# A change to a kernel

A Trainium2 kernel in raw Bass. Each change is traced through the code before it is run; then its result is given, and at the end why.

## The inputs

From the reference program:

~~~python
D_MODEL = 1024
BATCH = 1
SEQ = 256
DEPTH = 1
PLE_DIM = 256
SGU_CHUNK = 128
SGU_GROUPS = 8
SGU_WIDTH = D_MODEL
SGU_GROUP_DIM = SGU_WIDTH // SGU_GROUPS
ATT_HEADS = 16
HEAD_DIM = 64
ATT_WIDTH = ATT_HEADS * HEAD_DIM
MOBA_BLOCK = 256
MOBA_TOPK = 3
Q_CHUNK = 64
REL_BUCKETS = 32
REL_MAX_DIST = 1024
D_FF = 4 * D_MODEL
EPS = 1e-6
SPLITS = (SGU_WIDTH, SGU_WIDTH, ATT_WIDTH, ATT_WIDTH, ATT_WIDTH, D_MODEL, D_MODEL)
IN_COLS = sum(SPLITS)
_gather_blocks = jax.vmap(jax.vmap(lambda blocks, idx: blocks[idx]))
SSD_HEAD_DIM = 64
D_SSD = D_MODEL
SSD_HEADS = D_SSD // SSD_HEAD_DIM
SSD_GROUPS = 2
SSD_STATE = 128
CONV_K = 4
SSD_CHUNK = 128
CONV_CH = D_SSD + 2 * SSD_GROUPS * SSD_STATE
ATTN_HEAD_DIM = 64
D_ATTN = D_MODEL
ATTN_Q_HEADS = D_ATTN // ATTN_HEAD_DIM
ATTN_KV_HEADS = 2
Q_PER_KV = ATTN_Q_HEADS // ATTN_KV_HEADS
D_KV = ATTN_KV_HEADS * ATTN_HEAD_DIM
WINDOW = 128
ATTN_SCALE = ATTN_HEAD_DIM ** -0.5
D_MIX = D_SSD + D_ATTN
MOE_GROUPS = 8
TOP_K = 2
def setup_inputs(seed=0):
    out = dict(first_inputs(seed))
    for name, value in second_inputs(seed + 1).items():
        if name != "x":
            out[name + "_2"] = value
    return out
def setup_inputs(seed=0):
    import zlib
    import numpy as np
    out = dict(_drawn_inputs(seed))
    spreads = {}
    factors = {'ln_v_g': 3.988,
     'ln_v_b': 6.666,
     'norm_ple_g': 5.083,
     'conv_b_2': 2.727,
     'd_skip_2': 6.491,
     'ssd_norm_2': 3.778,
     'attn_sinks_2': 5.111,
     'attn_norm_2': 2.793,
     'norm_ffn_2': 4.178,
     'norm_final_2': 2.818}
    for name, (base, spread) in spreads.items():
        noise = np.random.default_rng([zlib.crc32(name.encode()), seed]).standard_normal(out[name].shape)
        drawn = base * np.exp(spread * noise) if base else spread * noise
        out[name] = __import__('jax').numpy.asarray(drawn.astype(out[name].dtype))
    for name, factor in factors.items():
        out[name] = (out[name] * factor).astype(out[name].dtype)
    return out
~~~

## The kernel

This version passes the check below. Parts that the changes do not touch are left out, as marked.

~~~python
from contextlib import ExitStack
import math
import numpy as np
import concourse.bass as bass
from concourse import mybir
F32 = mybir.dt.float32
F32R = mybir.dt.float32r
I32 = mybir.dt.int32
ALU = mybir.AluOpType
ACT = mybir.ActivationFunctionType
AX_X = mybir.AxisListType.X
P = 128
D = 1024
S = 256
MT = S // P
KT = D // P
HEADS, DH = 16, 64
# ... lines 18 to 23 left out
CT = 12
# ... lines 25 to 35 left out
Q_SCALE = DH ** -0.5
# ... lines 37 to 48 left out
for _name, _n in (("norm_mix_g", 8), ("norm_ffn_g", 8), ("norm_ple_g", 8), ("norm_mix_2", 8),
                  ("conv_w", TAPS * CT), ("conv_b", CT), ("ssd_norm", 8), ("attn_norm", 8), ("norm_ffn_2", 8)):
# ... lines 51 to 59 left out
    return users[-1] if users else None
def program(nc, x_in, p_in, norm_mix_g, w_in, w_sgu, b_sgu, ln_v_g, ln_v_b, rel_bias, w_out, norm_ffn_g,
            w_ff1, w_ff2, norm_ple_g, w_ple_gate, w_ple_proj, norm_final_g, norm_mix_2, w_in_2, conv_w,
# ... lines 63 to 68 stand in the diff
        if kind in ("u", "v", "q", "k", "va", "ga", "gb"):
            at = ["u", "v", "q", "k", "va", "ga", "gb"].index(kind) * D
            return columns(w_in, at + 512 * j, 512)
# ... lines 72 to 82 left out
    with ExitStack() as ctx:
        def sb(name, shape, dt=F32):
            return ctx.enter_context(nc.sbuf_tensor(name, shape, dt))
        def sem(name):
            return ctx.enter_context(nc.semaphore(name))
# ... lines 88 to 107 left out
        soft = sb("soft", [P, 2, 384])
        softT = sb("softT", [P, 2, 384])
        cols = sb("cols", [P, NROWS + KT])
        ident = sb("ident", [P, P])
        upper = sb("upper", [P, P])
# ... lines 113 to 119 left out
        stats = sb("stats", [P, 16])
# ... lines 121 to 123 left out
        heads4 = sb("heads4", [P, 4, HEADS])
# ... lines 125 to 131 left out
        def area(n, k=1):
            return areas[:, n:n + k, :].rearrange("p a n -> p (a n)")
        def rows_area(n):
            return area(n).rearrange("p (m c) -> p m c", m=MT)
        def cols_area(n, tiles=KT):
            return area(n, tiles * S // 2048).rearrange("p (k t) -> p k t", k=tiles)
        xn = rows_area(9)
        v_rows, uT, qT, kT, va, sgaT, sgbT = (rows_area(0), cols_area(1), cols_area(2), cols_area(3),
# ... lines 140 to 146 stand in the diff
        small_rows, final_rows = area(5)[0:NROWS, 0:P], area(5)[0:KT, P:2 * P]
        ln_vecs = rows_area(4)
        hid = area(9)
        final_g = area(8)[:, 0:D]
        xg = rows_area(7)
        p_rows = area(8)[:, 1024:1536].rearrange("p (m c) -> p m c", m=MT)
        pT_hi, pT_lo = hid_hi[:, 0:2, :], hid_lo[:, 0:2, :]
        p_proj = rows_area(9)
        gate_rows = rows_area(5)
        q2T, xraw, xc, sz = (cols_area(0), area(1, 2)[:, 0:CT * (S + TAPS - 1)].rearrange("p (c t) -> p c t", c=CT),
                             area(3, 2)[:, 0:CT * S].rearrange("p (c t) -> p c t", c=CT), rows_area(5))
        scale_row = area(6)[:, 0:S]
        xtok, xdt, y, att = rows_area(6), rows_area(7), rows_area(8), rows_area(9)
        k2T = area(4)[:, 1024:1536].rearrange("p (g t) -> p g t", g=2)
# ... lines 161 to 167 stand in the diff
        dts = dts_all[:, :].rearrange("p (n m h) -> p n m h", n=16, m=MT)
        t_all = rows_area(1)
        gains = rows_area(5)
        routerw = area(4)[:, 512:512 + KT * (EG + NE)].rearrange("p (k n) -> p k n", k=KT)
# ... lines 172 to 174 left out
        logits = area(3)[:, 0:144].rearrange("p (m e) -> p m e", m=MT)
        one_hot = area(3)[:, 1100:1100 + 768].rearrange("p (n m e) -> p n m e", n=6, m=MT)
        marks, above_b, ones_b = (area(3)[:, 1100 + 128 * n:1100 + 128 * n + 64].bitcast(mybir.dt.bfloat16) for n in range(3))
        marks = marks.rearrange("p (m e) -> p m e", m=MT)
        def routing(at, *dims):
# ... lines 180 to 182 left out
            return area(3)[:, at:at + n].rearrange(spec, m=MT, **dict(zip(letters, dims)))
# ... lines 184 to 189 left out
        banks = [four_banks[b // 4][:, b % 4, :] for b in range(8)]
# ... lines 191 to 203 left out
        squares, mean_ready, root_ready, rstd_ready = sem("squares"), sem("mean_ready"), sem("root_ready"), sem("rstd_ready")
# ... lines 205 to 209 left out
        scored, scores_taken, peak_ready, probs_ready = sem("scored"), sem("scores_taken"), sem("peak_ready"), sem("probs_ready")
# ... lines 211 to 217 left out
        w_exp, conv_ready, xc_ready, pads_zero = sem("w_exp"), sem("conv_ready"), sem("xc_ready"), sem("pads_zero")
        x_turned, xtok_a, xtok_d, xdt_ready = sem("x_turned"), sem("xtok_by_scalar"), sem("xtok_by_vector"), sem("xdt_ready")
        sums_ready, cb_ready = sem("sums_ready"), sem("cb_ready")
# ... lines 221 to 227 stand in the diff
        t_made, t_rounded, t_ready, routed, route_max, route_exp, marks_ready, ranks_made, marks_done = (
            sem("t_made"), sem("t_rounded"), sem("t_ready"), sem("routed"), sem("route_max"), sem("route_exp"), sem("marks_ready"), sem("ranks_made"), sem("marks_done"))
# ... lines 230 to 234 left out
        gate_kept, flags_made, logits_kept = sem("gate_kept"), sem("flags_made"), sem("logits_kept")
        left_made, half_projected, half_added = sem("left_made"), sem("half_projected"), sem("half_added")
# ... lines 237 to 243 stand in the diff
        out_ready = sem("out_ready")
        half_downed, half_scattered, row_scattered, out_by_scalar = (sem("half_downed"), sem("half_scattered"), sem("row_scattered"),
# ... lines 246 to 251 left out
            def link(ins):
                count[0] += 1
                ins.then_inc(step, 1)
                eng.wait_ge(step, count[0])
# ... lines 256 to 261 left out
        def pieces(q):
# ... lines 263 to 267 left out
            return [(source[:, :, DH * g:DH * g + DH].unsqueeze(2).to_broadcast([P, at, 2, DH]), twice(hi, g), twice(lo, g))
# ... lines 269 to 273 left out
        def expert_panel(w, e, odd):
            s = {"up": 0, "down": 2, "gate": 4}[w] + e
            place = area(6 + 2 * e, 2) if w == "gate" and not odd else slots[:, s, :]
            return place.rearrange("p (k n) -> p k n", k=4 if w == "down" else 8)
        TURNS = [(xn, "norm_mix_g"), (None, None), (x, "norm_ffn_g"), (x, "norm_ple_g"),
                 (x, "norm_mix_2"), (att, "attn_norm"), (y, "ssd_norm"), (x, "norm_ffn_2")]
# ... lines 280 to 284 left out
        FIRST, SECOND = pair_of(AT["z", 0]), pair_of(AT["z", 1])
# ... lines 286 to 321 left out
        def _(sp):
            sp.dma_start(x[:, :, :], x_in[0].rearrange("(m p) c -> p m c", p=P)).then_inc(x_loaded, 16)
            for q in range(2 * NP):
# ... lines 325 to 332 left out
                if q == 1:
                    sp.dma_start(table[0:BUCKETS, :], rel_bias).then_inc(table_loaded, 16)
                    sp.dma_start(area(6)[0:BUCKETS + 1, 0:LINE], bucket_of_line).then_inc(table_loaded, 16)
                    sp.dma_start(w_s, w_sgu[0].rearrange("g t s -> t g s")).then_inc(ws_loaded, 16)
                if q == 3:
                    sp.dma_start(ln_vecs[:, 0, :], ln_v_g.to_broadcast([P, D])).then_inc(ln_loaded, 16)
                    sp.dma_start(ln_vecs[:, 1, :], ln_v_b.to_broadcast([P, D])).then_inc(ln_loaded, 16)
                    sp.dma_start(b_row.rearrange("p g t -> p (g t)"),
                                 b_sgu.rearrange("a g t -> a (g t)").to_broadcast([P, D])).then_inc(ln_loaded, 16)
                if q == 11:
                    for n, v in enumerate((dt_bias, a_log, d_skip, attn_sinks)):
                        sp.dma_start(heads4[:, n, :], v.to_broadcast([P, HEADS])).then_inc(heads_loaded, 16)
# ... lines 345 to 405 left out
        def _(pool):
# ... lines 407 to 409 left out
            for made in (upper[:, :], above[:, :], one[:, :], ones[:, :]):
# ... lines 411 to 413 left out
            nc.gpsimd.affine_select(out=upper[:, :], in_=upper[:, :], compare_op=ALU.is_ge, fill=0.0, base=0,
# ... lines 415 to 427 left out
            pool.dma_start(line_dram, soft[0:HEADS, :, :].rearrange("p a b -> p (a b)")[:, 0:LINE]).then_inc(line_stored, 16)
            pool.wait_ge(line_stored, 16)
            pool.wait_ge(sgu_mixed, 4)
            pool.dma_start(bias, bass.AP(line_dram.tensor, 0, [[1, P], [LINE, HEADS], [1, S]])).then_inc(bias_loaded, 16)
            pool.wait_ge(scores_taken, HEADS)
            pool.dma_start(final_g, norm_final_g.rearrange("(a n) -> a n", a=1).to_broadcast([P, D])).then_inc(final_loaded, 16)
            pool.dma_start(p_rows, p_in[0, 0].rearrange("(m p) c -> p m c", p=P)).then_inc(p_loaded, 16)
            for half in range(2):
# ... lines 436 to 439 left out
                nc.gpsimd.tensor_tensor(xg[:, :, at], x[:, :, at], final_g[:, at].unsqueeze(1).to_broadcast([P, MT, 512]),
# ... lines 441 to 446 left out
            pool.wait_ge(row_ready, 1)
            for j in range(3):
# ... lines 449 to 454 stand in the diff
            pool.dma_start(routerw[:, :, 0:EG], columns(w_router_group, 0, EG)).then_inc(router_loaded, 16)
            pool.dma_start(routerw[:, :, EG:], columns(w_router_expert, 0, NE)).then_inc(router_loaded, 16)
# ... lines 457 to 468 left out
        def _(act):
            link = linker(act, act_step)
            act_ = nc.scalar.activation
            def sum_squares(src, n, squared, first=0):
                for i in range(D // n):
                    part = slice(n * i, n * i + n)
                    last = act_(squared[:, 0, part], src[:, 0, part], ACT.Square,
                                accum_out=stats[:, first + i:first + i + 1])
                last.then_inc(squares, 1)
# ... lines 478 to 484 left out
            def norm_x(ready, count, squared):
                load_roots()
                act.wait_ge(ready, count)
                sum_squares(x, D, squared)
                norm(None, MT)
                act.wait_ge(rstd_ready, norms[0])
            def turn(t, places=range(4)):
                _, gain = TURNS[t]
                for b in places:
# ... lines 494 to 508 left out
            def empty(kind, j):
                p = AT[kind, j]
                act.wait_ge(panel_done, p + 1)
                for b, engine in enumerate(EMPTIED_BY[kind]):
# ... lines 513 to 528 left out
                    elif kind in ("q", "k", "q2"):
                        dst = {"q": qT, "k": kT, "q2": q2T}[kind][:, 4 * j + 2 * b:4 * j + 2 * b + 2, :]
                        ins = act_(dst.rearrange("p k t -> p (k t)"), bank[:, :], ACT.Copy,
                                   scale=1.0 if kind == "k" else Q_SCALE)
# ... lines 533 to 555 left out
            def head_exp(n):
                b, sign = n % 2, 1.0 if n < HEADS else -1.0
                late, early = blocks(n)
                act.wait_ge(peak_ready if n < HEADS else scores_taken, n + 1)
                act_(soft[:, b, late], soft[:, b, late], ACT.Exp, bias=peak[:, n % 4, 0:1], scale=sign,
                     accum_out=head_sum[:, n % 4, 0:1])
                last = act_(soft[:, b, early], soft[:, b, early], ACT.Exp, bias=peak[:, n % 4, 1:2], scale=sign,
                            accum_out=head_sum[:, n % 4, 1:2])
# ... lines 564 to 566 left out
            def pair_turned(j):
# ... lines 568 to 570 left out
                act_(softT_flat[:, 0:512], banks[6][:, :], ACT.Copy).then_inc(softT_ready, 1)
                act_(softT_flat[:, 512:768], banks[7][:, 0:S], ACT.Copy).then_inc(softT_ready, 1)
            def round_merged(n, first, last_one, groups):
                act.wait_ge(merged, n)
                act_(merged_hi[:, first:last_one, :], sgbT[:, first:last_one, :], ACT.Copy, scale=0.5).then_inc(hT_a, groups)
            def head_turned(n):
# ... lines 577 to 579 left out
                act_(softT[:, n % 2, :], banks[6 + n % 2][:, 0:384], ACT.Copy).then_inc(softT_ready, 1)
            def head_scaled(n):
# ... lines 582 to 585 left out
                act_(att[:, 1, DH * h:DH * h + DH], bank[:, 448:512], ACT.Copy, scale=head_sum[:, n % 4, 2:3]).then_inc(heads_kept, 1)
# ... lines 587 to 594 left out
            act_(xn[:, 1, :], x[:, 1, :], ACT.Copy, scale=stats[:, 9:10]).then_inc(xn_a, 1)
# ... lines 596 to 689 left out
            act_(dts[:, 2], dts[:, 1], ACT.Exp, scale=-1.0).then_inc(dt_exp, 1)
            act.wait_ge(heads_loaded, 64)
            act_(heads4[:, 1, :], heads4[:, 1, :], ACT.Exp).then_inc(w_exp, 1)
            act.wait_ge(dt_in, 2)
            act_(dts[:, 4], dts[:, 3], ACT.Ln).then_inc(dt_log, 1)
# ... lines 695 to 697 left out
            for step in range(HEADS):
# ... lines 699 to 703 left out
                if step == 3:
                    act.wait_ge(sums_ready, 1)
                    act_(dts[:, 8], dts[:, 6], ACT.Exp)
                    act_(dts[:, 9, 0], dts[:, 7, 0], ACT.Exp).then_inc(end_exp, 1)
# ... lines 708 to 711 left out
            def conv_silu(j):
                act.wait_ge(conv_ready, 4 * j + 4)
# ... lines 714 to 723 left out
            for b in (1, 3):
                act.wait_ge(x_turned, b + 1)
                act_(xtok[:, b // 2, 512:1024], x_turn_bank(b)[:, :], ACT.Copy).then_inc(xtok_a, 1)
# ... lines 727 to 762 stand in the diff
            act.wait_ge(mean_ready, norms[0])
            act_(stats[:, 4:6], stats[:, 4:6], ACT.Sqrt).then_inc(root_ready, 1)
            act.wait_ge(rstd_ready, norms[0])
            for m, g in ((0, 0), (0, 1), (1, 0)):
                act.wait_ge(y_gated, m + 1)
                part = slice(512 * g, 512 * g + 512)
                last = act_(xtok[:, m, part], y[:, m, part], ACT.Square, accum_out=stats[:, 2 * m + g:2 * m + g + 1])
            last.then_inc(squares, 1)
# ... lines 771 to 777 left out
            for half in range(2):
                turn(T_FFN2, (2 * half + 1,))
                for m in range(MT):
                    part = slice(512 * half, 512 * half + 512)
                    last = act_(rows_area(2)[:, m, part], x[:, m, part], ACT.Square,
                                accum_out=stats[:, 2 * half + m:2 * half + m + 1])
            last.then_inc(squares, 1)
            norm(T_FFN2, MT)
            act.wait_ge(rstd_ready, norms[0])
            for m in range(MT):
                last = act_(diagonals[:, m, :], ident[:, :], ACT.Copy, scale=stats[:, 8 + m:9 + m])
            last.then_inc(t_rounded, 1)
            for m in range(MT):
                act.wait_ge(t_made, 3 + m)
                act_(t_hi[:, m, :], t_all[:, m, :], ACT.Copy, scale=stats[:, 8 + m:9 + m]).then_inc(t_rounded, 1)
# ... lines 793 to 796 left out
            act_(step_exp, steps, ACT.Exp)
            act_(group_exp, from_top, ACT.Exp).then_inc(route_exp, 1)
# ... lines 799 to 801 left out
            def experts(couple, odd, first=False, last=False):
# ... lines 803 to 815 left out
                act_(gates_seen[:, :], banks[3][:, 0:S], ACT.Copy, accum_out=gate_of_slot).then_inc(gate_kept, 1)
# ... lines 817 to 819 left out
                for half in range(2):
# ... lines 821 to 825 left out
                    act_(to, banks[half][:, :], ACT.Copy, scale=gate_of_slot).then_inc(ye_a, 1)
# ... lines 827 to 853 left out
            act_(area(6)[:, 1024:1536], banks[7][:, :], ACT.Square, accum_out=stats[:, 3:4]).then_inc(squares, 1)
            norm(None, MT)
            act.wait_ge(rstd_ready, norms[0])
            for m in range(MT):
                act.wait_ge(half_gained, m + 1)
                act_(xn[:, m, 0:512], xn[:, m, 0:512], ACT.Copy, scale=stats[:, 8 + m:9 + m]).then_inc(out_by_scalar, 1)
# ... lines 860 to 862 left out
        def _(pe):
            mm, turn_tile = nc.tensor.matmul, nc.tensor.transpose
# ... lines 865 to 938 left out
            def score_pair(j):
                if j:
                    pe.wait_ge(scores_taken, 2 * j)
# ... lines 942 to 944 left out
                for e in range(2):
                    mm(banks[4 + e][:, 0:P], qT[rows[e], j, 0:P], kT[rows[e], j, 0:P], start=True, stop=True).then_inc(scored, 1)
# ... lines 947 to 971 left out
            def values(n, v, c0):
# ... lines 973 to 976 left out
                mm(bank[:, 448:512], softT[:, b, 128:256], v[:, 1, c0:c0 + DH], start=False, stop=True).then_inc(heads_out, 1)
# ... lines 978 to 1104 left out
            for m in range(MT):
                last = mm(banks[5][:, P * m:P * m + P], mix_scale[:, m:m + 1].to_broadcast([P, P]), ident[:, :], start=True, stop=True)
# ... lines 1107 to 1125 left out
                                   w, (every, k, slice(2 * P, 3 * P)), k == 0, k == KT - 1)
            last.then_inc(panel_done, 1)
            a = dts[:, 5]
            pe.wait_ge(dt_ready, 1)
            for m in range(MT):
                mm(banks[7][:, HEADS * m:HEADS * m + HEADS], upper[:, :], a[:, m, :], start=True, stop=True)
            mm(banks[7][:, 32:48], ones[:, :], a[:, 0, :], start=True, stop=True).then_inc(small_made, 1)
            banks_empty(p)
            def score_pair_2(j):
                pe.wait_ge(scores_taken, HEADS + 2 * j)
                rows = [slice(DH * e, DH * e + DH) for e in range(2)]
                for e in range(2):
                    mm(banks[4 + e][:, 0:S], q2T[rows[e], j, P:S], k2T[rows[e], j // 4, :], start=True, stop=True)
                for e in range(2):
                    mm(banks[4 + e][:, S:384], q2T[rows[e], j, 0:P], k2T[rows[e], j // 4, 0:P], start=True, stop=True)\
                        .then_inc(scored, 1)
            for step in range(HEADS):
# ... lines 1143 to 1145 left out
                if step == 2:
                    pe.wait_ge(sums_ready, 1)
                if step >= 1:
                    turn_probs(HEADS + step - 1)
                if step >= 2:
                    values(HEADS + step - 2, v2, DH * ((step - 2) // 8))
            turn_probs(2 * HEADS - 1)
            values(2 * HEADS - 2, v2, DH)
# ... lines 1154 to 1156 left out
            values(2 * HEADS - 1, v2, DH)
# ... lines 1158 to 1170 left out
            pe.wait_ge(scores_taken, 2 * HEADS)
            for m in range(MT):
                for g in range(SSD_G):
                    last = mm(banks[5][:, 256 * m + P * g:256 * m + P * g + P], xc[:, 8 + g, P * m:P * m + P],
# ... lines 1175 to 1190 left out
            pe.wait_ge(xtok_d, 2)
            pe.wait_ge(xtok_a, 2)
# ... lines 1193 to 1195 left out
            def diagonal(m):
                pe.wait_ge(xdt_ready, 1)
                if m:
                    pe.wait_ge(off_taken, 1)
# ... lines 1200 to 1239 stand in the diff
            def project_state(j, group, fresh=None):
                p = AT["wo2", j]
                pe.wait_ge(w_ready, 2 * p + group + 1)
# ... lines 1243 to 1263 left out
            def route(half):
                pe.wait_ge(hT_d, 4 * T_FFN2 + half + 1)
                pe.wait_ge(hT_a, 4 * T_FFN2 + half + 1)
                for m in range(MT):
                    for k in range(4 * half, 4 * half + 4):
                        last = mm(banks[m][:, 0:72], hT[:, k, P * m:P * m + P], routerw[:, k, :], start=(k == 0), stop=(k == KT - 1))
# ... lines 1270 to 1274 left out
            def keep_rows(*places):
                for b in places:
                    last = mm(banks[4 + b][:, :], ident[:, :], x[:, b // 2, 512 * (b % 2):512 * (b % 2) + 512], start=True, stop=False)
# ... lines 1278 to 1281 left out
            for m in range(MT):
                pe.wait_ge(t_made, 3 + m)
                for half in range(2):
# ... lines 1285 to 1292 left out
                    mm(bank[:, :], minus_ident[:, :], t_hi[:, m, part], start=False, stop=True).then_inc(left_made, 1)
# ... lines 1294 to 1299 left out
            mm(ranks[:, 2 * NE:3 * NE], ones_b, marks[:, 1, :], start=False, stop=True).then_inc(ranks_made, 1)
# ... lines 1301 to 1434 left out
        def _(dve):
            link = linker(dve, dve_step)
            tt, ts, stt = nc.vector.tensor_tensor, nc.vector.tensor_scalar, nc.vector.scalar_tensor_tensor
            copy, recip = nc.vector.tensor_copy, nc.vector.reciprocal
            norms = [0]
            def sum_squares(src, n, squared, first=1):
                for i in range(D // n):
                    part = slice(n * i, n * i + n)
                    last = nc.vector.tensor_tensor_reduce(squared[:, 1, part], src[:, 1, part], src[:, 1, part], 1.0, 0.0,
                                                          ALU.mult, ALU.add, stats[:, first + i:first + i + 1])
                link(last)
            def rstd(n_stats, width, in_halves=False, between=()):
                norms[0] += 1
                dve.wait_ge(squares, norms[0])
                if in_halves:
                    link(tt(stats[:, 0:n_stats], stats[:, 0:n_stats], stats[:, n_stats:2 * n_stats], ALU.add))
                ts(stats[:, 4:4 + n_stats], stats[:, 0:n_stats], 1.0 / width, EPS, ALU.mult, ALU.add).then_inc(mean_ready, 1)
# ... lines 1452 to 1479 left out
            def hidden(j, next_split):
# ... lines 1481 to 1489 left out
                for b in range(2):
# ... lines 1491 to 1494 left out
                    tt(rest, part, rounded, ALU.subtract).then_inc(hid_ready, 1)
# ... lines 1496 to 1518 left out
            def head_scores(n):
# ... lines 1520 to 1526 left out
                if n >= HEADS:
# ... lines 1528 to 1530 left out
                    last.then_inc(scores_taken, 1)
                    return
                tt(soft[:, b, late], bank[:, late], mask, ALU.add)
                tt(soft[:, b, early], bank[:, early], own, ALU.add).then_inc(scores_taken, 1)
                dve.wait_ge(scores_taken, n + 1)
                nc.vector.tensor_reduce(peak[:, n % 4, 0:1], soft[:, b, late], AX_X, ALU.max, negate=True)
                nc.vector.tensor_reduce(peak[:, n % 4, 1:2], soft[:, b, early], AX_X, ALU.max, negate=True).then_inc(peak_ready, 1)
            def head_norm(n):
# ... lines 1539 to 1542 left out
                ts(soft[:, b, early], soft[:, b, early], head_sum[:, n % 4, 3:4], None, ALU.mult).then_inc(inverse_ready, 1)
# ... lines 1544 to 1557 left out
            def split_merged(first, last_one, groups):
# ... lines 1559 to 1561 left out
                stt(flat(merged_lo), flat(sgbT), 0.5, flat(merged_hi), ALU.mult, ALU.subtract).then_inc(hT_d, groups)
# ... lines 1563 to 1570 left out
            ts(xn[:, 0, :], x[:, 0, :], stats[:, 8:9], None, ALU.mult).then_inc(xn_d, 1)
            dve.wait_ge(rows_turned, 1)
            copy(cols[:, :], banks[4][:, 0:NROWS + KT]).then_inc(cols_ready, 1)
# ... lines 1574 to 1585 left out
            copy(soft[0:HEADS, :, :].rearrange("p a b -> p (a b)")[:, 0:LINE], banks[5][0:HEADS, :]).then_inc(line_copied, 1)
            dve.wait_ge(ws_turned, 1)
            copy(w_sT[:, 0:4, :].rearrange("p g t -> p (g t)"), banks[6][:, :])
            copy(w_sT[:, 4:8, :].rearrange("p g t -> p (g t)"), banks[7][:, :]).then_inc(wsT_ready, 1)
# ... lines 1590 to 1600 left out
            ts(stats[:, 14:16], stats[:, 14:16], 1.0 / D, EPS, ALU.mult, ALU.add).then_inc(v_mean, 1)
# ... lines 1602 to 1687 left out
            tt(dtw_lo[:, :, :], dtw[:, :, :], dtw_hi[:, :, :], ALU.subtract).then_inc(dtw_ready, 1)
# ... lines 1689 to 1709 left out
            dve.wait_ge(squares, norms[0])
# ... lines 1711 to 1713 left out
            ts(stats[:, 6:8], stats[:, 6:8], 1.0 / D, EPS, ALU.mult, ALU.add).then_inc(mean_ready, 2)
# ... lines 1715 to 1721 left out
            copy(scale_row, banks[5][:, 0:S]).then_inc(row_ready, 1)
# ... lines 1723 to 1725 left out
            def conv(c):
# ... lines 1727 to 1732 left out
                for tap in range(TAPS - 1):
                    link(last)
                    last = stt(xc[:, c, :], xraw[:, c, tap:tap + S], col("conv_w", tap * CT + c), xc[:, c, :],
                               ALU.mult, ALU.add)
                last.then_inc(conv_ready, 1)
# ... lines 1738 to 1742 left out
            link(tt(dts[:, 0], banks[4][:, S:S + 32].rearrange("p (m h) -> p m h", m=MT),
                    heads4[:, 0:1, :].to_broadcast([P, MT, HEADS]), ALU.add))
            stt(dts[:, 1], dts[:, 0], -1.0, dts[:, 0], ALU.mult, ALU.max).then_inc(dt_in, 1)
            ts(neg_sink[:, :], heads4[:, 3, :], -1.0, None, ALU.mult).then_inc(sink_ready, 1)
            dve.wait_ge(sink_ready, 1)
            dve.wait_ge(dt_exp, 1)
            ts(dts[:, 3], dts[:, 2], 1.0, None, ALU.add).then_inc(dt_in, 1)
            dve.wait_ge(dt_in, 2)
            link(ts(dts[:, 10], dts[:, 3], 1.0, None, ALU.subtract))
            link(ts(dts[:, 11], dts[:, 10], 0.0, None, ALU.is_equal))
            dve.wait_ge(dt_log, 1)
            tt(dts[:, 12], dts[:, 4], dts[:, 11], ALU.add)
            link(tt(dts[:, 10], dts[:, 10], dts[:, 11], ALU.add))
            link(recip(dts[:, 13], dts[:, 10]))
            link(tt(dts[:, 12], dts[:, 12], dts[:, 13], ALU.mult))
            link(tt(dts[:, 12], dts[:, 12], dts[:, 2], ALU.mult))
            link(ts(dts[:, 13], dts[:, 0], 0.0, None, ALU.max))
            link(tt(dts[:, 0], dts[:, 12], dts[:, 13], ALU.add))
            dve.wait_ge(w_exp, 1)
            stt(dts[:, 5], dts[:, 0], -1.0, heads4[:, 1:2, :].to_broadcast([P, MT, HEADS]), ALU.mult, ALU.mult)\
# ... lines 1763 to 1769 left out
            for step in range(HEADS + 2):
                if step < HEADS:
                    head_scores(HEADS + step)
                if step >= 2:
                    head_output(HEADS + step - 2)
                if step == 0:
                    dve.wait_ge(small_made, SUMS_MADE)
                    copy(dts[:, 14, 0], banks[7][:, 32:48])
                    link(copy(dts[:, 6].rearrange("p m h -> p (m h)"), banks[7][:, 0:32]))
                    tt(dts[:, 7, 0], dts[:, 14, 0], dts[:, 6, 0], ALU.subtract).then_inc(sums_ready, 1)
                if step in (3, 7):
                    empty("xbc", 1 + step // 4)
                if step - 1 in SPLIT_AT:
                    split(2 * AT["xbc", 2] + SPLIT_AT.index(step - 1))
                if 4 <= step <= CT:
# ... lines 1785 to 1787 left out
            tt(cbm.rearrange("p m g l -> p (m g) l"), banks[5][:, :].rearrange("p (n l) -> p n l", n=4),
               upper[:, :].unsqueeze(1).to_broadcast([P, 4, P]), ALU.mult).then_inc(cb_ready, 1)
            for b in (0, 2):
                dve.wait_ge(x_turned, b + 1)
                copy(xtok[:, b // 2, 0:512], x_turn_bank(b)[:, :]).then_inc(xtok_d, 1)
            dve.wait_ge(xtok_a, 2)
            dve.wait_ge(xtok_d, 2)
            by_head = lambda rows: rows.rearrange("p (h d) -> p h d", h=HEADS)
            spread = lambda v: v.unsqueeze(2).to_broadcast([P, HEADS, DH])
            for m in range(MT):
                last = tt(by_head(xdt[:, m, :]), by_head(xtok[:, m, :]), spread(dts[:, 0, m, :]), ALU.mult)
# ... lines 1799 to 1801 left out
            copy(b_tok.rearrange("p g n -> p (g n)"), banks[5][:, 0:256]).then_inc(b_ready, 1)
            dve.wait_ge(end_exp, 1)
# ... lines 1804 to 1827 stand in the diff
                dve.wait_ge(emptied_a, emptied("a", AT["z", 1]))
                dve.wait_ge(z_ready, 1)
# ... lines 1830 to 1840 left out
            def add_att(half):
                dve.wait_ge(x_ready, X_OUT1)
                dve.wait_ge(panel_done, AT["wo2", 2 + half] + 1)
# ... lines 1844 to 1868 stand in the diff
                hs = slice(8 * half, 8 * half + 8)
                last = tt(xde[:, 512 * half:512 * half + 512].rearrange("p (h d) -> p h d", h=8),
# ... lines 1871 to 1879 stand in the diff
            dve.wait_ge(root_ready, norms[0])
            recip(att_scale[:, :], stats[:, 4:6]).then_inc(rstd_ready, 1)
# ... lines 1882 to 1890 left out
            link(nc.vector.tensor_tensor_reduce(xtok[:, 1, 512:], part, part, 1.0, 0.0, ALU.mult, ALU.add, stats[:, 3:4]))
            norms[0] += 1
            dve.wait_ge(squares, norms[0])
            ts(stats[:, 4:8], stats[:, 0:4], 2.0 / D, EPS, ALU.mult, ALU.add).then_inc(mean_ready, 1)
# ... lines 1895 to 1911 left out
            for m in range(MT):
                last = ts(logits[:, m, :], banks[m][:, 0:72], stats[:, 8 + m:9 + m], None, ALU.mult)
# ... lines 1914 to 1936 left out
            tt(from_top, scores[:, :, 0, :], tops[:, :, 0:1].to_broadcast([P, MT, EG]), ALU.subtract).then_inc(route_max, 1)
# ... lines 1938 to 1942 left out
            def finish_routing():
                link(nc.vector.tensor_reduce(gate_sum[:, 0, :], ranks[:, 2 * NE:3 * NE], AX_X, ALU.max))
                copy(count_i[:, 0:NE], ranks[:, 2 * NE:3 * NE])
                copy(count_i[:, NE:NE + 1], gate_sum[:, 0, :]).then_inc(marks_done, 1)
# ... lines 1947 to 1962 left out
            def choose(couple, at_pair, first=False):
# ... lines 1964 to 1967 left out
                tt(pick_r[:, :, :, :], slots4, place[:, :, at].unsqueeze(3).to_broadcast([P, MT, 4, SLOTS]), ALU.is_equal).then_inc(picked, 1)
            def choose_gates(couple, at_pair):
                at = bass.ds(at_pair * 4, 4)
                dve.wait_ge(picked, couple + 1)
                tt(pick_g[:, :, :, :], pick, one_hot[:, 3][:, :, at].unsqueeze(3).to_broadcast([P, MT, 4, SLOTS]), ALU.mult).then_inc(picked_g, 1)
            def gather(couple, half, bank=1):
                dve.wait_ge(gathered, 4 * couple + 2 * half + 2)
                copy(xeT[:, 4 * half + 2:4 * half + 4].rearrange("p k o s -> p (k o s)"), banks[bank][:, :]).then_inc(xe_d, 1)
            def experts(couple, at_pair, odd, first=False, last=False):
# ... lines 1977 to 1990 left out
                ts(put[:, :, :].rearrange("p m t -> p (m t)"), banks[3][:, 0:S], 0.0, None, ALU.is_gt).then_inc(put_ready, 1)
# ... lines 1992 to 2010 left out
            with dve.If(fullest > SLOTS):
                for r in range(1, PASSES):
                    couples = PAIRS // 2
                    ts(place, place, -float(SLOTS), None, ALU.add).then_inc(moved, 1)
# ... lines 2015 to 2063 left out
~~~

## The check

Each version is built for the chip and then run in the instruction-level simulator with its race detector on. The run must end, and the outputs must be finite and agree with the reference within bounds. A version can fail by a data race, a semaphore race, a deadlock, NaN or inf, wrong values, a read of memory that it has not written, or a refusal by the build. The simulator fills memory that was never written with NaN and refuses most reads of bytes that still belong to an earlier tile.

## Change 1, to the kernel above

~~~diff
--- before.py
+++ after.py
@@ -63,6 +63,7 @@
             conv_b, dt_bias, a_log, d_skip, ssd_norm, attn_sinks, attn_norm, w_out_2, norm_ffn_2,
             w_router_group, w_router_expert, w_gate, w_up, w_down, norm_final, bucket_of_line, out):
     line_dram = nc.dram_tensor("bias_line", (HEADS, LINE), F32).ap()
+    sums_dram = nc.dram_tensor("decay_sums", (MT, HEADS, P), F32).ap()
     def columns(w, c0, n):
         return w[0, :, c0:c0 + n].rearrange("(k p) n -> p k n", p=P)
     def panel_source(kind, j):
@@ -140,7 +141,7 @@
                                              rows_area(4), cols_area(5), cols_area(6))
         merged_hi = hid_hi[:, 0:KT, :]
         b_row = area(5)[:, 1024:2048].rearrange("p (g t) -> p g t", g=GROUPS)
-        softT_flat = softT[:, :, :].rearrange("p b n -> p (b n)")
+        soft_flat, softT_flat = (v[:, :, :].rearrange("p b n -> p (b n)") for v in (soft, softT))
         bias = area(7, 2).rearrange("p (h j) -> p h j", h=HEADS)
         w_s = area(7)[:, 0:1024].rearrange("p (g s) -> p g s", g=GROUPS)
         w_sT = area(7)[:, 1024:2048].rearrange("p (g s) -> p g s", g=GROUPS)
@@ -161,7 +162,7 @@
         v2 = area(4)[:, 1536:1792].rearrange("p (m c) -> p m c", m=MT)
         b_tok = area(4)[:, 1792:2048].rearrange("p (g n) -> p g n", g=2)
         dt_cols = area(3)[0:HEADS, 0:S]
-        decay = area(1).rearrange("p (h l) -> p h l", h=HEADS)
+        decay = [area(1 - m).rearrange("p (h l) -> p h l", h=HEADS) for m in range(MT)]
         state = area(2)[:, 0:1024]
         xde = area(2)[:, 1024:2048]
         cbm = sb("cbm_all", [P, 512])[:, :].rearrange("p (m g l) -> p m g l", m=MT, g=2)
@@ -221,7 +222,8 @@
         small_made, small_turned = sem("small_product_made"), sem("small_tile_turned")
         LINE_MADE, DT_MADE, ROW_MADE, SUMS_MADE, CB_MADE = range(1, 6)
         P_TURNED, DT_TURNED, B_TURNED = range(1, 4)
-        end_exp, seg_made, decay_exp, decay_ready = sem("end_exp"), sem("seg_made"), sem("decay_exp"), sem("decay_ready")
+        end_exp, decay_exp, decay_ready = sem("end_exp"), sem("decay_exp"), sem("decay_ready")
+        sums_stored, sums_spread, skipped = sem("sums_stored"), [sem(f"sums_spread_{m}") for m in range(MT)], sem("skipped")
         diag_made, diag_taken, xde_ready, state_made, state_ready, off_made = (sem("diag_made"), sem("diag_taken"), sem("xde_ready"),
                                                                                sem("state_made"), sem("state_ready"), sem("off_made"))
         y_gated = sem("y_gated")
@@ -237,7 +239,7 @@
         inverse_ready = sem("inverse_ready")
         z_ready = sem("z_ready")
         b_ready, off_taken, att_added = sem("b_ready"), sem("off_taken"), sem("att_added")
-        seg_ready_a, seg_ready_d = sem("seg_by_scalar"), sem("seg_by_vector")
+        seg_ready = sem("seg_ready")
         mix_gain, p_kept, row_ready, xbc_scaled = (sem("mix_gain"), sem("p_kept"), sem("row_ready"),
                                                              sem("xbc_scaled"))
         downed, ye_a, ye_d, scattered = sem("downed"), sem("ye_by_scalar"), sem("ye_by_vector"), sem("scattered")
@@ -449,6 +451,27 @@
                 pool.wait_ge(emptied_a, emptied("a", AT["xbc", j]))
                 part = xraw[:, 4 * j:4 * j + 2, TAPS - 1:]
                 nc.gpsimd.tensor_tensor(part, part, scale_row.unsqueeze(1).to_broadcast([P, 2, S]), ALU.mult).then_inc(xbc_scaled, 1)
+                if j == 0:
+                    pool.wait_ge(sums_ready, 1)
+                    pool.dma_start(bass.AP(sums_dram.tensor, 0, [[1, P], [HEADS * P, MT], [P, HEADS]]), dts[:, 6]).then_inc(sums_stored, 16)
+            pool.wait_ge(sums_stored, 16)
+            for m in range(MT):
+                if m == 0:
+                    pool.wait_ge(conv_ready, CT)
+                else:
+                    pool.wait_ge(scores_taken, 2 * HEADS)
+                pool.dma_start(decay[m], bass.AP(sums_dram.tensor, m * HEADS * P, [[0, P], [P, HEADS], [1, P]])).then_inc(sums_spread[m], 16)
+            for m in range(MT):
+                pool.wait_ge(sums_spread[m], 16)
+                for h in range(HEADS):
+                    last = nc.gpsimd.tensor_scalar(decay[m][:, h, :], decay[m][:, h, :], dts[:, 6, m, h:h + 1], 0.0, ALU.subtract, ALU.min)
+                    if h % 4 == 3:
+                        last.then_inc(seg_ready, 1)
+            pool.wait_ge(xtok_a, 2)
+            pool.wait_ge(xtok_d, 2)
+            for m in range(MT):
+                nc.gpsimd.tensor_tensor(y[:, m, :].rearrange("p (h d) -> p h d", h=HEADS), xtok[:, m, :].rearrange("p (h d) -> p h d", h=HEADS),
+                                        heads4[:, 2, :].unsqueeze(2).to_broadcast([P, HEADS, DH]), ALU.mult).then_inc(skipped, 1)
             pool.wait_ge(y_gated, MT + 1)
             pool.dma_start(gains[:, 0, :], norm_ffn_2.to_broadcast([P, D])).then_inc(gains_loaded, 16)
             pool.dma_start(gains[:, 1, :], norm_final.rearrange("(a n) -> a n", a=1).to_broadcast([P, D])).then_inc(gains_loaded, 16)
@@ -727,36 +750,26 @@
             act.wait_ge(emptied_a, emptied("a", AT["z", 1]))
             act_(sz[:, :, 0:512], sz[:, :, 0:512], ACT.Silu).then_inc(z_ready, 1)
             turn(T_ATT, (2, 3))
-            def segments(n):
-                m, q = n // 4, n % 4
-                act.wait_ge(seg_made, n + 1)
-                if m:
-                    act.wait_ge(diag_made, m)
-                for h in range(4):
-                    last = act_(decay[:, 4 * q + h, :], banks[FIRST + n % 2][:, P * h:P * h + P], ACT.Relu,
-                                bias=dts[:, 6, m, 4 * q + h:4 * q + h + 1], scale=-1.0)
-                last.then_inc(seg_ready_a, 1)
             def decay_exps(*places):
                 for n in places:
-                    act.wait_ge(seg_ready_a if n % 2 else seg_ready_d, n // 2 + 1)
-                    part = decay[:, 4 * (n % 4):4 * (n % 4) + 4, :].rearrange("p h l -> p (h l)")
-                    act_(part, part, ACT.Exp, scale=-1.0 if n % 2 else 1.0).then_inc(decay_exp, 1)
-            segments(1)
+                    act.wait_ge(seg_ready, n + 1)
+                    part = decay[n // 4][:, 4 * (n % 4):4 * (n % 4) + 4, :].rearrange("p h l -> p (h l)")
+                    act_(part, part, ACT.Exp).then_inc(decay_exp, 1)
             decay_exps(0, 1)
             split(2 * AT["wo2", 3])
-            segments(3)
             decay_exps(2, 3)
             split(2 * AT["wo2", 3] + 1)
             act.wait_ge(heads_kept, 2 * HEADS)
-            act_(rows_area(0)[:, 0, :], att[:, 0, :], ACT.Square, accum_out=stats[:, 0:1]).then_inc(squares, 1)
+            for half in range(2):
+                last = act_(softT_flat[:, 0:512], att[:, 0, 512 * half:512 * half + 512], ACT.Square,
+                            accum_out=stats[:, 2 * half:2 * half + 1])
+            last.then_inc(squares, 1)
             split(2 * AT["wo2", 0])
             act.wait_ge(state_made, 1)
             for g in range(SSD_G):
                 last = act_(state[:, 512 * g:512 * g + 512], banks[FIRST + g][:, :], ACT.Copy)
             last.then_inc(state_ready, 1)
-            segments(5)
             decay_exps(4, 5)
-            segments(7)
             decay_exps(6, 7)
             load_roots()
             norms[0] += 1
@@ -1200,40 +1213,24 @@
                 for n in range(HEADS):
                     if n % 4 == 0:
                         pe.wait_ge(decay_ready, 4 * m + n // 4 + 1)
-                    last = mm(banks[SECOND + n // 8][:, DH * (n % 8):DH * (n % 8) + DH], decay[:, n, :],
+                    last = mm(banks[SECOND + n // 8][:, DH * (n % 8):DH * (n % 8) + DH], decay[m][:, n, :],
                               xdt[:, m, DH * n:DH * n + DH], start=True, stop=True)
                 last.then_inc(diag_made, 1)
-            def segments(*places):
-                for n in places:
-                    m, q = n // 4, n % 4
-                    if n >= 2:
-                        pe.wait_ge(seg_ready_a if n % 2 else seg_ready_d, n // 2)
-                    for i in range(4):
-                        last = mm(banks[FIRST + n % 2][:, P * i:P * i + P], a[:, m, 4 * q + i:4 * q + i + 1].to_broadcast([P, P]),
-                                  upper[:, :], start=True, stop=True)
-                    last.then_inc(seg_made, 1)
-            segments(0, 1)
             project_out(2, True, True, (2,), fresh=T_ATT)
-            segments(2)
             project_out(2, True, True, (3,), fresh=T_ATT)
-            segments(3)
             pe.wait_ge(b_ready, 1)
             project_out(3, True, True, (0,))
             diagonal(0)
             pe.wait_ge(xde_ready, 1)
-            pe.wait_ge(seg_ready_a, 2)
-            pe.wait_ge(seg_ready_d, 2)
             for g in range(SSD_G):
                 last = mm(banks[FIRST + g][:, :], b_tok[:, g, :], xde[:, 512 * g:512 * g + 512], start=True, stop=True)
             last.then_inc(state_made, 1)
             project_out(3, True, True, (1,))
             pe.wait_ge(state_ready, 1)
-            segments(4, 5)
             pe.wait_ge(diag_taken, 2)
             for g in range(SSD_G):
                 last = mm(banks[SECOND + g][:, :], xc[:, 10 + g, P:S], state[:, 512 * g:512 * g + 512], start=True, stop=True)
             last.then_inc(off_made, 1)
-            segments(6, 7)
             project_out(3, True, True, (2,))
             diagonal(1)
             project_out(3, True, True, (3,))
@@ -1804,24 +1801,14 @@
             dve.wait_ge(xdt_ready, 1)
             tt(by_head(xde), by_head(xdt[:, 0, :]), spread(dts[:, 9, 0]), ALU.mult).then_inc(xde_ready, 1)
             dve.wait_ge(cb_ready, 1)
-            def segments(n):
-                m, q = n // 4, n % 4
-                dve.wait_ge(seg_made, n + 1)
-                if m:
-                    dve.wait_ge(diag_made, m)
-                for h in range(4):
-                    last = ts(decay[:, 4 * q + h, :], banks[FIRST + n % 2][:, P * h:P * h + P], dts[:, 6, m, 4 * q + h:4 * q + h + 1],
-                              0.0, ALU.subtract, ALU.min)
-                last.then_inc(seg_ready_d, 1)
             def decays(n):
                 m, q = n // 4, n % 4
                 dve.wait_ge(decay_exp, n + 1)
-                part = decay[:, 4 * q:4 * q + 4, :]
+                part = decay[m][:, 4 * q:4 * q + 4, :]
                 tt(part, part, cbm[:, m, q // 2:q // 2 + 1, :].to_broadcast([P, 4, P]), ALU.mult).then_inc(decay_ready, 1)
-            def skip(m):
-                link(tt(by_head(y[:, m, :]), by_head(xtok[:, m, :]), spread(heads4[:, 2, :]), ALU.mult))
             def add_diagonal(m, half):
                 dve.wait_ge(diag_made, m + 1)
+                dve.wait_ge(skipped, m + 1)
                 part = y[:, m, 512 * half:512 * half + 512]
                 tt(part, banks[SECOND + half][:, :], part, ALU.add).then_inc(diag_taken, 1)
             def gate(m, *halves):
@@ -1844,25 +1831,25 @@
                 for m in range(MT):
                     part = x[:, m, 512 * half:512 * half + 512]
                     stt(part, banks[4 + 2 * m + half][:, :], att_scale[:, m:m + 1], part, ALU.mult, ALU.add).then_inc(att_added, 1)
-            segments(0)
             decays(0)
-            segments(2)
             decays(1)
             split(2 * AT["wo2", 3])
             decays(2)
             decays(3)
-            skip(0)
             split(2 * AT["wo2", 3] + 1)
             add_diagonal(0, 0)
             add_diagonal(0, 1)
             split(2 * AT["wo2", 0])
-            skip(1)
             dve.wait_ge(heads_kept, 2 * HEADS)
-            sum_squares(att, D, rows_area(0))
+            for half in range(2):
+                last = nc.vector.tensor_tensor_reduce(soft_flat[:, 0:512], att[:, 1, 512 * half:512 * half + 512],
+                                                      att[:, 1, 512 * half:512 * half + 512], 1.0, 0.0, ALU.mult, ALU.add,
+                                                      stats[:, 2 * half + 1:2 * half + 2])
+            link(last)
             norms[0] += 1
             dve.wait_ge(squares, norms[0])
+            link(tt(stats[:, 0:2], stats[:, 0:2], stats[:, 2:4], ALU.add))
             ts(stats[:, 4:6], stats[:, 0:2], 1.0 / D, EPS, ALU.mult, ALU.add).then_inc(mean_ready, 1)
-            segments(4)
             decays(4)
             dve.wait_ge(off_made, 1)
             for half in range(2):
@@ -1871,9 +1858,9 @@
                           banks[SECOND + half][:, :].rearrange("p (h d) -> p h d", h=8),
                           dts[:, 8, 1, hs].unsqueeze(2).to_broadcast([P, 8, DH]), ALU.mult)
             last.then_inc(off_taken, 1)
-            segments(6)
             decays(5)
             dve.wait_ge(off_taken, 1)
+            dve.wait_ge(skipped, 2)
             link(tt(y[:, 1, :], y[:, 1, :], xde, ALU.add))
             decays(6)
             decays(7)
~~~

### Trace

1. Hunks in order.
- `sums_dram`: new DRAM tensor (2, 16, 128).
- `soft_flat`: flat [P, 768] view of `soft`.
- `decay`: a list, area 1 for m=0 and area 0 for m=1.
- Semaphores: `seg_made`, `seg_ready_a` and `seg_ready_d` go; `sums_stored`, `sums_spread[0..1]`, `skipped` and `seg_ready` come.
- Pool: stores `dts[:, 6]`, spreads it to all partitions, subtracts and clamps, and makes the skip product in `y` (area 8).
- ACT: `segments` goes, `decay_exps` counts on `seg_ready`, and att squares move to `softT_flat` with stats 0 and 2.
- PE: `segments` and two seg waits go from the FIRST banks.
- DVE: `segments` and `skip` go, waits on `skipped` come, and squares move to `soft_flat` with stats 1 and 3.

2. Do the DRAM indices agree? The store puts `dts[p, 6, m, h]` at `p + 2048*m + 128*h`, from `[[1, P], [HEADS * P, MT], [P, HEADS]]`; the last element is 127+2048+1920 = 4095, inside 4096. The load for m reads `2048*m + 128*h + l` with partition step 0. So `decay[m][s, h, l]` receives the running sum at l, the value the removed matmul of broadcast `a` with `upper` made. Both sides have 4096 elements in the store and 128×16×128 in each load.

3. Are the bytes ready at each transfer? `dts[:, 6]` is copied under `link`, and the next DVE op raises `sums_ready`; Pool waits 1. The loads follow `pool.wait_ge(sums_stored, 16)`, the full count, and the arithmetic follows `sums_spread[m] >= 16`. The Trainium skill's DMA page warns that two transfers in flight on one semaphore can satisfy a partial count; here each load has its own. Closed.

4. Is the store legal? Its destination's last step is 128 elements, so it is one descriptor per element: 4096 four-byte pieces. The DMA page calls this slow, not illegal. Over 16 engines that is about 256 per engine. It is issued from Pool, and the 65,535 limit on that page concerns SP and ACT. Whether the builder objects to a strided last dimension is not shown; this stays a residual risk.

5. Does area 1 still hold live data when `decay[0]` lands? `xraw` spans 12×259 = 3108 columns, all of area 1 and 1060 of area 2. Its last readers are the convolutions; each ends with `last.then_inc(conv_ready, 1)`, and the load waits for 12. All taps are read by then. `t_all` in area 1 comes much later, behind the gating and norm.

6. Does area 0 still hold `q2T`? `score_pair_2` reads it on PE, and `head_scores` raises `scores_taken` after its reads of the scored banks. Pool waits for 32, so all 16 second-layer heads are past PE. The former square scratch `rows_area(0)` would have collided with `decay[1]`, and the diff moves both writers away.

7. Can Pool's new waits close a cycle? At j=0 the tensor_tensor raises `xbc_scaled` first, and then Pool waits for `sums_ready`. DVE raises that at step 0 of its head loop. The tiles of xbc panels 1 and 2 that Pool scales are emptied by ACT only at steps 3 and 7, so Pool's j=1 and j=2 work would not come before that anyway. The convolutions of the loop start at step 4. DVE needs no product of j=1 for step 0 on the printed lines.
Then conv_ready=12 and scores_taken=32 fall inside the DVE loop, before DVE reaches `decays(0)`. Pool waits on `xtok_a` and `xtok_d` only after all eight `seg_ready` increments, and both come from code ahead of the decay sections. No cycle.

8. Counts of the chain. Pool raises `seg_ready` at h=3, 7, 11, 15 for each m: 1..8. ACT place n waits n+1: n=0 waits 1 (m=0, h 0..3), n=3 waits 4, n=4 waits 5 (m=1, h 0..3), n=7 waits 8. `decay_exp` goes to n+1, `decays(n)` multiplies the same four heads, and `diagonal(m)` waits `4*m + n//4 + 1`. The last trip, m=1 with n=12, waits 8. All match.
An increment on the fourth Pool op must cover the first three: each Q7 core runs its share in order and an instruction completes when all eight are done, so it does. The pointer scalar, dts and decay use the same partitions, so no core reads another's bytes. No operand is PSUM.
The value is min(sum_l − sum_s, 0), and ACT now uses scale 1 everywhere. The odd groups formerly carried a Relu of the opposite sign and scale −1; the result is the same.

9. PE banks after the removal. FIRST was first written by `segments(0, 1)` at that point without a new wait for n<2, so earlier PE waits already freed it. The state matmul writes it later, so removal of the two seg waits loses nothing: no segment data lives there. `state_ready` still covers ACT's read. For SECOND, `diagonal(0)` waits on `decay_ready`, raised by DVE after `decay_exp`, which ACT raises after its `act.wait_ge(emptied_a, emptied("a", AT["z", 1]))`. `off_taken` and `diag_taken` keep their places.

10. Skip in `y`. Pool reads `xtok` after both halves' semaphores. `heads4[:, 2]` has no direct Pool wait, but ACT waits `heads_loaded` 64 before its Exp of `heads4`, ahead of its `xtok_a` increments, so the order is transitive. Area 8 formerly held `final_g` and `p_rows`, whose first-layer consumers precede this; the lines between that might name area 8 are left out. `add_diagonal(m)` waits `skipped >= m + 1`, and the off-diagonal add waits 2. Squares that overwrite `xtok` wait on `y_gated`, which follows those adds, so Pool's reads are done.

11. Square scratch. `heads_kept >= 32` on both engines means every value matmul has consumed softT and every transpose has consumed soft. ACT writes stats 0 and 2 for row block 0; DVE writes 1 and 3 for row block 1. `stats[0:2] + stats[2:4]` gives 0+2 and 1+3, and `link` separates that sum from `ts`. `squares` is raised once, so `norms` still agrees. Later ACT writes of stats 0..2 wait for `rstd_ready`, after DVE's read.
Does the second half's write over the same 512 scratch columns race with the first? Nothing reads these columns, and each pair sits on one engine whose queue is strict FIFO. The Trainium skill's VectorE page says the next op waits for the pipe to empty, but warns that this does not make a read-after-write safe; here there is no read-back. How the detector treats it is not shown, so a small risk remains.

12. Semaphores: three removed, five added, a net of two; the total is not printable against 256. `sums_dram` is DRAM and the other names are views, so SBUF does not grow.

13. Forecast: a pass. The riskiest new access is the load into area 0, closed by `pool.wait_ge(scores_taken, 2 * HEADS)`. Residual doubts are the strided four-byte store at the build and the repeated scratch writes.

Verdict before the run: it passes the check (chance of passing: 69 in 100).

### Result

The version was refused by the build.

~~~text
ValueError: Your last dimension for decay_sums ap.ap=[[1, 128], [128, 32]] isn't contiguous! This results in O(n) DMAs for 1 element each. Fix or silence with `dma_start(..., allow_slow_non_contiguous=True)` or `with nc.allow_non_contiguous_dma(reason=...)`, which add [1, 1] padding
  line 2048, in kernel: program(nc, *args, out)
  line 407, in program: @block.gpsimd
  line 456, in _: pool.dma_start(bass.AP(sums_dram.tensor, 0, [[1, P], [HEADS * P, MT], [P, HEADS]]), dts[:, 6]).then_inc(sums_stored, 16)
~~~

## Trying a fix

Step 4 left this open: the `sums_dram` store ends in the 128-element step over heads that the message prints as `[128, 32]`, MT and HEADS merged. Swapping the DRAM layout only moves that step into the loads, so heads must reach the partitions before the store.

~~~diff
--- before.py
+++ after.py
@@ -454,5 +454,5 @@
                 if j == 0:
                     pool.wait_ge(sums_ready, 1)
-                    pool.dma_start(bass.AP(sums_dram.tensor, 0, [[1, P], [HEADS * P, MT], [P, HEADS]]), dts[:, 6]).then_inc(sums_stored, 16)
+                    pool.dma_start(bass.AP(sums_dram.tensor, 0, [[P, HEADS], [HEADS * P, MT], [1, P]]), cbm[0:HEADS, 0]).then_inc(sums_stored, 16)
             pool.wait_ge(sums_stored, 16)
             for m in range(MT):
@@ -1143,4 +1143,5 @@
             for m in range(MT):
                 mm(banks[7][:, HEADS * m:HEADS * m + HEADS], upper[:, :], a[:, m, :], start=True, stop=True)
+                mm(banks[7][0:HEADS, 64 + P * m:64 + P * m + P], a[:, m, :], upper[:, :], start=True, stop=True)
             mm(banks[7][:, 32:48], ones[:, :], a[:, 0, :], start=True, stop=True).then_inc(small_made, 1)
             banks_empty(p)
@@ -1772,4 +1773,5 @@
                 if step == 0:
                     dve.wait_ge(small_made, SUMS_MADE)
+                    copy(cbm[0:HEADS, 0], banks[7][0:HEADS, 64:64 + S].rearrange("p (m l) -> p m l", m=MT))
                     copy(dts[:, 14, 0], banks[7][:, 32:48])
                     link(copy(dts[:, 6].rearrange("p m h -> p (m h)"), banks[7][:, 0:32]))
@@ -1783,4 +1785,5 @@
             turn(T_ATT, (0, 1))
             dve.wait_ge(small_made, CB_MADE)
+            dve.wait_ge(sums_stored, 16)
             tt(cbm.rearrange("p m g l -> p (m g) l"), banks[5][:, :].rearrange("p (n l) -> p n l", n=4),
                upper[:, :].unsqueeze(1).to_broadcast([P, 4, P]), ALU.mult).then_inc(cb_ready, 1)
~~~

Two matmuls of `a` with `upper` give the sums by head, and the store then ends in 128 contiguous elements. `cbm` has its own tensor and is refilled only after `sums_stored`; no space is added. `sums_ready` still guards bank 7 before `turn_probs(17)`. Whether bank 7's columns 64 to 319 are idle earlier rests on left-out lines, and the repeated square scratch may still be reported as a race. Chance of passing: 66 in 100.

The patched version failed with a data race.

~~~text
RaceCondition: Single-core race (core 0)
WRITE(softT) without proper synchronization with prior op WRITE(softT) which is Activation instruction #393, but this WRITE is only synchronized with Activation instructions through #379.
Prior Instruction I-3612 : ACT Activation wait:S[heads_kept]>=32 out=[dt.float32@softT_set:[[768, 128], [1, 512]], dt.float32@stats_set:[[16, 128], [1, 1]]] in=[dt.float32@areas_set+18432:[[20480, 128], [1, 512]], 0, 1, 0] func=ActivationFunctionType.Square 
Current Instruction I-3613 : ACT Activation out=[dt.float32@softT_set:[[768, 128], [1, 512]], dt.float32@stats_set+2:[[16, 128], [1, 1]]] in=[dt.float32@areas_set+18944:[[20480, 128], [1, 512]], 0, 1, 0] func=ActivationFunctionType.Square  update:S[squares]++1
~~~

### A second try, on top of the first

The build's refusal is gone; the run now shows a second fault that it hid. I-3612 and I-3613 are the two ACT squares of `att[:, 0]`. Both write `softT_flat[:, 0:512]` and accumulate into stats 0 and 2. The second carries no wait, so it is synchronized only through ACT instruction 379, while the first is 393. Change 1 caused this: the former single square wrote 1024 separate columns, and `softT` has only 768, so the halves now share 512. FIFO order does not order the two writes, contrary to the hope of trace step 11. The repair must await the first half's completion; `link` does that on ACT. The DVE loop repeats the slip on `soft_flat[:, 0:512]` with `link` only after its last half, so its `link` moves inside the loop.

~~~diff
--- before.py
+++ after.py
@@ -762,4 +762,6 @@
             act.wait_ge(heads_kept, 2 * HEADS)
             for half in range(2):
+                if half:
+                    link(last)
                 last = act_(softT_flat[:, 0:512], att[:, 0, 512 * half:512 * half + 512], ACT.Square,
                             accum_out=stats[:, 2 * half:2 * half + 1])
@@ -1849,5 +1851,5 @@
                                                       att[:, 1, 512 * half:512 * half + 512], 1.0, 0.0, ALU.mult, ALU.add,
                                                       stats[:, 2 * half + 1:2 * half + 2])
-            link(last)
+                link(last)
             norms[0] += 1
             dve.wait_ge(squares, norms[0])
~~~

Each second square now starts after the first has finished, on both engines. `link` raises and awaits the engine's own step counter, so no cycle can form, and `squares` still rises once. DVE's later sum also finds both of its stats complete. The run stopped at this report, so later places are untested: Pool's skip product in `y` and the reads of `heads4` may still race. Chance of passing: 74 in 100.

The patched version passed the check.

The run confirms that nothing else in the patched version fails the check; it was not run on a chip. The patch cures the refusal and keeps the whole change. Each `link` orders two scratch writes whose data nobody reads, so "FIFO order does not order the two writes" holds for the detector. The second patch only quiets the check: the sums in `stats` are the same without it. Nor is either patch the only way. The build's message offers a permission for the strided store, so heads need not reach the partitions first, and two halves that write separate bytes would need no wait. The DVE `link` was never tested alone. Bank 7's idle columns remain an assumption about left-out lines.

## Why change 1 failed

The rule comes from the build's message: as it puts it, a DMA's last dimension must be contiguous unless the call or an enclosing `with nc.allow_non_contiguous_dma(...)` gives a permission. The Trainium skill's DMA page says that a strided last dimension lowers to one descriptor per element and should be rearranged. Before the change the sums never passed through DRAM: matmuls of broadcast `a` with `upper` laid them along the row on every partition.

The second fault has its own rule: the detector asks for a wait or an explicit drain between two writes of the same bytes by ACT, or by DVE, even where nothing reads them. Before the change each engine squared its row block into its own row of `rows_area(0)`, and no column was written twice.

On a chip. The build refuses this version, so no program exists and nothing reaches a chip.

The trace in hindsight. Step 4 went wrong. It had found the fault, "Its destination's last step is 128 elements, so it is one descriptor per element: 4096 four-byte pieces", and then ruled "The DMA page calls this slow, not illegal." It left open whether the builder objects, though the check counts a refusal as a failure. Step 13 repeated the doubt as a residue and still forecast a pass.

Step 2's index arithmetic is right, but it checked which element goes where, not whether the last dimension is contiguous. Step 11 named the repeated scratch writes as a small risk; the first try's run reported the ACT pair as a race, so this doubt too should have weighed against a pass. The counts recounted in steps 5, 8 and 12 hold. The patched version ran the skip, spread and decay chain, with the store rearranged, and it passed.

To carry over. When a change in raw Bass adds a DMA, read the step of the last dimension on its DRAM side: if it is strided and neither the call nor an enclosing `with` gives a permission, this builder refuses it, however legal the transfer itself may be. When a scratch area shrinks so that two writes by ACT, or two by DVE, share bytes, give them separate bytes or put a wait or an explicit drain between them for the detector, even though they sit on one engine.
